# A change to a kernel

A Trainium2 kernel in raw Bass. Each change is traced through the code before it is run; then its result is given, and at the end why.

## The inputs

From the reference program:

~~~python
D_MODEL = 2048
BATCH = 1
SEQ = 256
DEPTH = 1
CHUNK = 64
Q_BLOCK = 128
MIX_WIDTH = D_MODEL
ATTN_WIDTH = MIX_WIDTH // 2
RET_WIDTH = MIX_WIDTH - ATTN_WIDTH
ATTN_HEADS = 8
HEAD_DIM = ATTN_WIDTH // ATTN_HEADS
KV_HEADS = 2
KV_WIDTH = KV_HEADS * HEAD_DIM
IDX_HEADS = 16
IDX_DIM = 64
TOPK_MAX = 256
RET_HEADS = 8
RET_DK = RET_WIDTH // RET_HEADS
RET_DV = RET_WIDTH // RET_HEADS
ROT_BASE = 10000.0
N_GROUPS = 4
EXPERTS_PER_GROUP = 8
N_EXPERTS = N_GROUPS * EXPERTS_PER_GROUP
TOP_EXPERTS = 2
EXPERT_FF = D_MODEL // 4
EPS = 1e-6
IN_SPLITS = (ATTN_WIDTH, KV_WIDTH, KV_WIDTH,
             IDX_HEADS * IDX_DIM, IDX_DIM, IDX_HEADS,
             RET_WIDTH, RET_WIDTH, RET_WIDTH, RET_WIDTH)
IN_WIDTH = sum(IN_SPLITS)
kernel_name = "hybrid_dsa_retention_hmoe"
_drawn_inputs = setup_inputs
def setup_inputs(seed: int = 0) -> dict:
    key = jax.random.key(seed)
    ks = jax.random.split(key, 16)
    f32 = jnp.float32
    def nrm(k, shape, fan_in):
        return jax.random.normal(k, shape, f32) * (fan_in ** -0.5)
    def gain(k, shape):
        return 1.0 + 0.01 * jax.random.normal(k, shape, f32)
    return {
        "x": jax.random.normal(ks[0], (BATCH, SEQ, D_MODEL), f32),
        "norm1_g": gain(ks[1], (DEPTH, D_MODEL)),
        "w_in": nrm(ks[2], (DEPTH, D_MODEL, IN_WIDTH), D_MODEL),
        "q_norm_g": gain(ks[3], (DEPTH, HEAD_DIM)),
        "k_norm_g": gain(ks[4], (DEPTH, HEAD_DIM)),
        "idx_k_ln_w": gain(ks[5], (DEPTH, IDX_DIM)),
        "idx_k_ln_b": 0.01 * jax.random.normal(ks[6], (DEPTH, IDX_DIM), f32),
        "ret_norm_g": gain(ks[7], (DEPTH, RET_WIDTH)),
        "w_out": nrm(ks[8], (DEPTH, MIX_WIDTH, D_MODEL), MIX_WIDTH),
        "norm2_g": gain(ks[9], (DEPTH, D_MODEL)),
        "w_group": nrm(ks[10], (DEPTH, D_MODEL, N_GROUPS), D_MODEL),
        "w_router": nrm(ks[11], (DEPTH, N_GROUPS, D_MODEL, EXPERTS_PER_GROUP), D_MODEL),
        "w1": nrm(ks[12], (DEPTH, N_EXPERTS, D_MODEL, EXPERT_FF), D_MODEL),
        "w3": nrm(ks[13], (DEPTH, N_EXPERTS, D_MODEL, EXPERT_FF), D_MODEL),
        "w2": nrm(ks[14], (DEPTH, N_EXPERTS, EXPERT_FF, D_MODEL), EXPERT_FF),
    }
def setup_inputs(seed=0):
    import zlib
    import numpy as np
    out = dict(_drawn_inputs(seed))
    spreads = {}
    factors = {'q_norm_g': 5.297,
     'k_norm_g': 6.074,
     'idx_k_ln_b': 4.309,
     'ret_norm_g': 4.447,
     'norm2_g': 3.047}
    for name, (base, spread) in spreads.items():
        noise = np.random.default_rng([zlib.crc32(name.encode()), seed]).standard_normal(out[name].shape)
        drawn = base * np.exp(spread * noise) if base else spread * noise
        out[name] = __import__('jax').numpy.asarray(drawn.astype(out[name].dtype))
    for name, factor in factors.items():
        out[name] = (out[name] * factor).astype(out[name].dtype)
    return out
~~~

## The kernel

This version passes the check below. Parts that the changes do not touch are left out, as marked.

~~~python
import math
from contextlib import ExitStack
import numpy as np
import concourse.bass as bass
from concourse import mybir
F32 = mybir.dt.float32
F32R = mybir.dt.float32r
I32 = mybir.dt.int32
U32 = mybir.dt.uint32
ALU = mybir.AluOpType
ACT = mybir.ActivationFunctionType
AX = mybir.AxisListType.X
P = 128
SEQ, D = 256, 2048
TH = SEQ // P
C = D // P
CHUNK = 64
HEADS, HD, KV = 8, 128, 2
IH, ID = 16, 64
TOPK = min(256, SEQ // 4)
GROUPS, PER_GROUP = 4, 8
EXPERTS, FF = 32, 512
J = FF // P
EPS = 1e-6
IN_WIDTH = 1024 + 256 + 256 + 1024 + 64 + 16 + 4 * 1024
AQ, AK, AV, IQ, IK, IW, RQ, RK, RV, RG = 0, 1024, 1280, 1536, 2560, 2624, 2640, 3664, 4688, 5712
NB = 512
BLOCKS = 14
BW = 2 * -(-IN_WIDTH // (2 * BLOCKS))
SLOTS = 64
PAIRS = EXPERTS // 2
PASSES = SEQ // SLOTS
SENT, HIDDEN, OFF = -3.0e38, -1.0e38, -1.0e30
ORDER = [3, 4, 5, 0, 1, 2] + list(range(6, BLOCKS))
BLOCK_UNITS = 8
UNITS = BLOCK_UNITS * BLOCKS
RAW = 4
SPLIT = 4
RING = 12
OUT_CHUNK = 0
MOE_CHUNK = C
PAIR_CHUNKS = 24
IDENT, BEFORE, ONES, COS, SIN, REL, IOTA = 0, 128, 256, 384, 512, 640, 896
CONSTS = IOTA + SEQ
SSQ, RSTD, QKS, QKR, MU, VAR, M8, NEG, SUM, RCP, RETS, RETR, EPS_AT, SSQ2, RSTD2 = (
    0, 2, 4, 24, 44, 48, 52, 68, 84, 100, 116, 132, 148, 150, 154)
LOG_GAMMA = [math.log1p(-2.0 ** (-5 - h)) for h in range(HEADS)]
def chunk_slot(k):
    return (k + 8) % RING
def chunk_landed(k):
    return 16 * (k // RING + 1)
def build(nc, x, norm1_g, w_in, q_norm_g, k_norm_g, idx_k_ln_w, idx_k_ln_b, ret_norm_g, w_out,
          norm2_g, w_group, w_router, w1, w3, w2, consts, out):
    ctx = ExitStack()
    with ctx:
        def sb(name, shape, dt=F32):
            return ctx.enter_context(nc.sbuf_tensor(name, shape, dt))
        def sem(name):
            return ctx.enter_context(nc.semaphore(name))
        base = (nc.sbuf_base + 31) // 32 * 32
        ring = sb("ring", [P, RING, 2048])
        zT_hi, zT_lo, w_hi, w_lo = (
            nc.alloc_sbuf_tensor_at(name, [P, 4096], F32R, offset=base + i * 4 * 4096)
            for i, name in enumerate(("zT_hi", "zT_lo", "w_hi", "w_lo")))
        xs = sb("xs", [P, TH, D])
        flat = sb("flat", [P, TH * IN_WIDTH])
        buf_a = sb("buf_a", [P, 4096])
        buf_b = sb("buf_b", [P, 4096])
        const = sb("const", [P, CONSTS])
        st = sb("st", [P, 160])
        flag = sb("flag", [P, 1], I32)
        idx8 = sb("idx8", [P, TH, 2, 8], U32)
        p_t = sb("p_t", [P, 2, 512])
        ps = ctx.enter_context(nc.psum_tensor("ps", [P, 8, 512], F32))
        proj = flat[:, :].rearrange("p (t n) -> p t n", t=TH)
        ident = const[:, IDENT:IDENT + P]
        before = const[:, BEFORE:BEFORE + P]
        ones = const[:, ONES:ONES + P]
        iota = const[:, IOTA:IOTA + SEQ]
        z = buf_a[:, :].rearrange("p (t n) -> p t n", t=TH)
        zT = buf_b[:, :].rearrange("p (c t) -> p c t", c=C)
        g_row = flat[:, 0:D]
        g2_row = flat[:, RV:RV + D]
        rot = buf_a[:, 0:2048].rearrange("p (a h d) -> p a h d", a=4, h=HEADS)
        sq = buf_a[:, 0:2 * 1280].rearrange("p (t n) -> p t n", t=TH)
        gain_q = buf_a[:, 3328:3456]
        gain_k = buf_a[:, 3456:3584]
        ln_w = buf_a[:, 3584:3648]
        ln_b = buf_a[:, 3648:3712]
        ik_dup = buf_a[:, 3712:3968].rearrange("p (t n) -> p t n", t=TH)
        prob = buf_a[:, 2048:4096].rearrange("p (b h s) -> p b h s", b=4, h=2)
# ... lines 92 to 104 left out
        def mixedT(c, n=1):
            base = (IN_WIDTH if c % 8 >= 4 else 0) + (IQ if c >= HEADS else 0) + (c % 4) * SEQ
            return flat[:, base:base + n * SEQ]
        rb = IN_WIDTH + RV
# ... lines 109 to 123 left out
        posm = flat[:, rb + 1616:rb + 1680].rearrange("p (t e) -> p t e", t=TH)
        h_e = flat[:, 0:2048].rearrange("p (c s) -> p c s", c=C)
        y_sb = flat[:, 2048:4096]
        pick_p = flat[:, 6800:7056].rearrange("p (t e s) -> p t e s", t=TH, e=2)
        gate_p = flat[:, 7056:7312].rearrange("p (t e s) -> p t e s", t=TH, e=2)
        gate_T = flat[:, 7312:7568]
        e_sb = flat[:, 7568:8080]
        hm = flat[:, 8080:8592]
        hm_T = flat[:, 8592:9104].rearrange("p (j s) -> p j s", j=J)
        x_v = x.rearrange("b (t p) d -> (b t) p d", p=P)
        out_v = out.rearrange("b (t p) d -> (b t) p d", p=P)
        w_in_v = w_in.rearrange("l (p c) n -> (l p) c n", c=C)
        w_out_v = w_out.rearrange("l (c p) n -> p (l c) n", p=P)
        w1_v = w1.rearrange("l e (p c) f -> (l e) p (c f)", c=C)
        w3_v = w3.rearrange("l e (p c) f -> (l e) p (c f)", c=C)
        w2_v = w2.rearrange("l e (p j) n -> (l e) p (j n)", j=J)
        landed = [sem(f"landed{i}") for i in range(RING)]
        x_in = [sem("x_in0"), sem("x_in1")]
        const_in, g1_in, gains_in = sem("const_in"), sem("g1_in"), sem("gains_in")
        ret_gain_in, g2_in, router_in = sem("ret_gain_in"), sem("g2_in"), sem("router_in")
        stored = sem("stored")
        ring_used = sem("ring_used")
        raw_landed = [sem(f"raw_landed{i}") for i in range(RAW)]
        hi_done, lo_done = sem("hi_done"), sem("lo_done")
        unit_used = sem("unit_used")
        z_done, z_turned = sem("z_done"), sem("z_turned")
        zT_hi_done, zT_lo_done = sem("zT_hi_done"), sem("zT_lo_done")
        zT_by_act, zT_by_dve = sem("zT_by_act"), sem("zT_by_dve")
        ssq_done, root_done, rstd_ready = sem("ssq_done"), sem("root_done"), sem("rstd_ready")
        evacuated = sem("evacuated")
        qk_ssq, qk_root, qk_done = sem("qk_ssq"), sem("qk_root"), sem("qk_done")
        qk_squared, qk_scaled = sem("qk_squared"), sem("qk_scaled")
        ik_var, ik_root = sem("ik_var"), sem("ik_root")
        eps_set = sem("eps_set")
        index_ready, rotated, silu_exp, silu_done = sem("index_ready"), sem("rotated"), sem("silu_exp"), sem("silu_done")
        bank_full, act_freed, dve_freed = sem("bank_full"), sem("act_freed"), sem("dve_freed")
        relu_read = sem("relu_read")
        scored, exp_done, prob_ready = sem("scored"), sem("exp_done"), sem("prob_ready")
# ... lines 162 to 175 left out
        def s(*us):
            return [("s", u, "dve") for u in us]
        def a(kind, *what):
            return [(kind, w, "act") for w in what]
# ... lines 180 to 188 left out
        def freed(n):
            who = uses[n][2]
            signal = {"act": act_freed, "dve": dve_freed, "inner": inner_ready}[who]
            return signal, sum(1 for w in uses[:n + 1] if w[2] == who)
        def bank(kind, what):
            return ps[:, 4 + number[(kind, what)] % 4, :]
        def zT_part(k):
            return zT[:, k % 4 * 4:k % 4 * 4 + 4, k // 4 * P:(k // 4 + 1) * P]
        def block_cols(pos):
            col = ORDER[pos] * BW
            return col, min(BW, IN_WIDTH - col)
        def unit(u):
            pos, e = u // BLOCK_UNITS, u % BLOCK_UNITS
            return pos, (2 * e, 2 * e + 1), block_cols(pos)[1]
        def split(buf, u):
            return buf[:, (u % SPLIT) * 1024:(u % SPLIT) * 1024 + 2 * unit(u)[2]]
        def raw(u):
            n = 2 * unit(u)[2]
            return ring[:, 8 + u // 2 % RAW, (u % 2) * n:(u % 2 + 1) * n]
        def width(th):
            return (th + 1) * P
        block = ctx.enter_context(nc.Block())
        @block.sync
        def _(sp):
            sp.dma_start(xs[:, 0, :], x_v[0]).then_inc(x_in[0], 16)
            sp.dma_start(xs[:, 1, :], x_v[1]).then_inc(x_in[1], 16)
            for q in range(UNITS // 2):
                if q >= RAW:
                    sp.wait_ge(lo_done, 2 * (q - RAW) + 2)
                at = ring[:, 8 + q % RAW, :]
                cq = q % 4
                col, n = block_cols(q // 4)
                sp.dma_start(at[:, 0:4 * n].rearrange("p (c n) -> p c n", c=4),
                             w_in_v[:, 4 * cq:4 * cq + 4, col:col + n]).then_inc(raw_landed[q % RAW], 16)
            def load(k, dst, src, wait):
                if wait is not None:
                    sp.wait_ge(ring_used, wait)
                sp.dma_start(dst, src).then_inc(landed[chunk_slot(k)], 16)
            for k in range(C):
                slot = chunk_slot(k)
                if k < 4:
                    sp.wait_ge(lo_done, UNITS - 6 + 2 * k)
                elif k == 4:
                    sp.wait_ge(unit_used, UNITS)
                nh, c = k // 8, k % 8 * 2
                load(k, ring[:, slot, :].rearrange("p (c n) -> p c n", c=2),
                     w_out_v[:, c:c + 2, nh * 1024:(nh + 1) * 1024], k - RING + 1 if k >= RING else None)
            def pair(it, number):
                for n in range(PAIR_CHUNKS):
                    k = MOE_CHUNK + n
                    if n < 16:
                        q, m = n // 4, n % 4
                        src = (w1_v if m < 2 else w3_v)[bass.ds(number * 2 + m % 2, 1), :, q * 2048:(q + 1) * 2048]
                    else:
                        q, m = (n - 16) // 2, n % 2
                        src = w2_v[bass.ds(number * 2 + m, 1), :, q * 2048:(q + 1) * 2048]
                    load(k, ring[:, chunk_slot(k), :], src.rearrange("o p n -> (o p) n"),
                         it * PAIR_CHUNKS + (k - RING + 1))
            def store(base):
                for i in range(4):
                    sp.wait_ge(added, base + 2 * i + 2)
                    th, cols = i // 2, slice(i % 2 * 1024, (i % 2 + 1) * 1024)
                    sp.dma_start(out_v[th][:, cols], xs[:, th, cols]).then_inc(stored, 16)
            with sp.Fori(0, PAIRS) as it:
                pair(it, it)
            sp.wait_ge(flag_ready, 1)
            over = sp.value_load(flag[0:1, 0:1], min_val=0, max_val=1)
            with sp.If(over > 0):
                with sp.Fori(1, PASSES) as pass_:
                    with sp.Fori(0, PAIRS) as number:
                        pair(pass_ * PAIRS + number, number)
                store(8 * (PASSES * PAIRS + 1))
            with sp.Else():
                store(8 * (PAIRS + 1))
            sp.wait_ge(stored, 16 * 4)
        @block.gpsimd
        def _(pool):
            pool.dma_start(g_row, norm1_g.partition_broadcast(P).rearrange("p l n -> p (l n)")).then_inc(g1_in, 16)
            pool.dma_start(const[:, :], consts).then_inc(const_in, 16)
            pool.wait_ge(z_turned, 8)
            for dst, src in ((gain_q, q_norm_g), (gain_k, k_norm_g), (ln_w, idx_k_ln_w), (ln_b, idx_k_ln_b)):
                pool.dma_start(dst, src.partition_broadcast(P).rearrange("p l n -> p (l n)")).then_inc(gains_in, 16)
            pool.wait_ge(gains_in, 64)
            for th in range(TH):
                pool.wait_ge(qk_scaled, th + 1)
                a_q = proj[:, th, AQ:AK].rearrange("p (h d) -> p h d", d=HD)
                a_k = proj[:, th, AK:AV].rearrange("p (h d) -> p h d", d=HD)
                pool.tensor_tensor(a_q, a_q, gain_q.unsqueeze(1).broadcast_to([P, HEADS, HD]), ALU.mult)
                pool.tensor_tensor(a_k, a_k, gain_k.unsqueeze(1).broadcast_to([P, KV, HD]), ALU.mult).then_inc(qk_done, 1)
            n = 0
            pool.wait_ge(const_in, 16)
            for part, blocks in ((RQ, 8), (RK, 10)):
                pool.wait_ge(evacuated, 2 * blocks)
                for th in range(TH):
                    v = proj[:, th, part:part + 1024].rearrange("p (h a d) -> p h a d", h=HEADS, a=2)
                    cos = const[:, COS + th * 64:COS + th * 64 + 64].unsqueeze(1).broadcast_to([P, HEADS, 64])
                    sin = const[:, SIN + th * 64:SIN + th * 64 + 64].unsqueeze(1).broadcast_to([P, HEADS, 64])
                    pool.tensor_tensor(rot[:, 0], v[:, :, 0, :], cos, ALU.mult)
                    pool.tensor_tensor(rot[:, 1], v[:, :, 1, :], sin, ALU.mult)
                    pool.tensor_tensor(rot[:, 2], v[:, :, 0, :], sin, ALU.mult)
                    pool.tensor_tensor(rot[:, 3], v[:, :, 1, :], cos, ALU.mult).then_inc(pool_order, 1)
                    n += 1
                    pool.wait_ge(pool_order, n)
                    pool.tensor_tensor(v[:, :, 0, :], rot[:, 0], rot[:, 1], ALU.subtract)
                    pool.tensor_tensor(v[:, :, 1, :], rot[:, 2], rot[:, 3], ALU.add).then_inc(rotated, 1)
                    pool.wait_ge(rotated, n)
            pool.wait_ge(bank_full, number[("o", 7)] + 1)
            pool.dma_start(gain_r, ret_norm_g.partition_broadcast(P).rearrange("p l n -> p (l n)")).then_inc(ret_gain_in, 16)
            pool.wait_ge(ret_ready, 1)
            pool.dma_start(g2_row, norm2_g.partition_broadcast(P).rearrange("p l n -> p (l n)")).then_inc(g2_in, 16)
            pool.dma_start(stage_g, w_group.rearrange("l (p c) g -> (l p) c g", c=C)).then_inc(router_in, 16)
            for g in range(GROUPS):
                pool.dma_start(stage_r[:, g], w_router[0, g].rearrange("(p c) e -> p c e", c=C)).then_inc(router_in, 16)
            pool.wait_ge(logits_done, 1)
            pool.memset(y_sb, 0.0).then_inc(y_ready, 4)
            pool.memset(gate_T, 0.0).then_inc(gate_T_ready, 1)
        @block.scalar
        def _(act):
            def norm_root(dst, src, n, signal):
                nc.scalar.activation(dst, src, ACT.Sqrt, bias=st[:, EPS_AT:EPS_AT + 1], scale=1.0 / n).then_inc(signal, 1)
            act.wait_ge(eps_set, 1)
            for th in range(TH):
                act.wait_ge(x_in[th], 16)
                nc.scalar.activation(buf_b[:, th * D:(th + 1) * D], xs[:, th, :], ACT.Square,
                                     accum_out=st[:, SSQ + th:SSQ + th + 1]).then_inc(ssq_done, 1)
            act.wait_ge(ssq_done, TH)
            norm_root(st[:, RSTD:RSTD + TH], st[:, SSQ:SSQ + TH], D, root_done)
            for k in range(8):
                act.wait_ge(z_turned, k + 1)
                nc.scalar.copy(zT_hi[:, k * 512:(k + 1) * 512], ps[:, k, :]).then_inc(zT_hi_done, 1)
            def round_unit(u):
                act.wait_ge(raw_landed[u // 2 % RAW], 16 * (u // 2 // RAW + 1))
                if u >= SPLIT:
                    act.wait_ge(unit_used, u - SPLIT + 1)
                nc.scalar.copy(split(w_hi, u), raw(u)).then_inc(hi_done, 1)
            def evacuate(pos):
                col, n = block_cols(pos)
                act.wait_ge(unit_used, BLOCK_UNITS * (pos + 1))
                for th in range(TH):
                    nc.scalar.activation(proj[:, th, col:col + n], ps[:, 2 * (pos % 2) + th, 0:n], ACT.Copy,
                                         scale=st[:, RSTD + th:RSTD + th + 1]).then_inc(evacuated, 1)
            def take(kind, what, dst, extra=None, func=None):
                act.wait_ge(bank_full, number[(kind, what)] + 1)
                if extra is not None:
                    act.wait_ge(*extra)
                src = bank(kind, what)
                src = src[:, 0:dst.shape[-1]] if len(dst.shape) == 2 else src
                if func is None:
                    nc.scalar.copy(dst, src).then_inc(act_freed, 1)
                else:
                    nc.scalar.activation(dst, src, func).then_inc(act_freed, 1)
            def flat2(ap):
                return ap.rearrange("p c t -> p (c t)")
            dots = [(th, jj, par) for th, jn in ((0, 2), (1, 4)) for jj in range(jn) for par in range(2)]
            def relus(*ns):
                for n in ns:
                    take("dots", dots[n], relu[:, n % 4, :], (relu_read, n - 3) if n >= 4 else None, ACT.Relu)
            def exps(*us):
                for u in us:
                    th = units[u][0]
                    act.wait_ge(scored, u + 1)
                    for b in range(2):
                        p_u = prob[:, u % 4, b, 0:width(th)]
                        last = nc.scalar.activation(p_u, p_u, ACT.Exp, bias=st[:, NEG + 2 * u + b:NEG + 2 * u + b + 1],
                                                    accum_out=st[:, SUM + 2 * u + b:SUM + 2 * u + b + 1])
                    last.then_inc(exp_done, 1)
            def take_pt(*us):
                for u in us:
                    if u >= 2:
                        act.wait_ge(bank_full, number[("o", u - 2)] + 1)
                    take("pt", u, p_t[:, u % 2, 0:2 * width(units[u][0])])
            def take_o(*us):
                for u in us:
                    th, pr = units[u]
                    act.wait_ge(bank_full, number[("o", u)] + 1)
                    nc.scalar.copy(mixedT(2 * pr, 2).rearrange("p (h t) -> p h t", h=2)[:, :, th * P:(th + 1) * P],
                                   bank("o", u)[:, 0:2 * P].rearrange("p (h t) -> p h t", h=2)).then_inc(act_freed, 1)
            def decays(*hs):
                for hh in hs:
                    if hh >= 4:
                        act.wait_ge(inner_ready, hh - 3)
                    nc.scalar.activation(decay[:, hh % 4, :], const[:, REL:REL + 256], ACT.Exp,
                                         scale=LOG_GAMMA[hh]).then_inc(decay_ready, 1)
            act.wait_ge(rstd_ready, 1)
            for u in range(UNITS):
                round_unit(u)
                if u % BLOCK_UNITS == 3 and u >= BLOCK_UNITS + 3:
                    evacuate(u // BLOCK_UNITS - 1)
                if u == 29:
                    act.wait_ge(ik_var, 1)
                    norm_root(st[:, VAR:VAR + 2], st[:, MU + 2:MU + 4], ID, ik_root)
                if u == 32:
                    take("ik", 0, ikT)
                    for k in range(3):
                        take("iq", k, flat2(iqT[:, 2 * k:2 * k + 2, :]))
                if u == 35:
# ... lines 385 to 396 left out
                if u == 57:
                    act.wait_ge(qk_ssq, 2)
                    norm_root(st[:, QKR:QKR + 20], st[:, QKS:QKS + 20], HD, qk_root)
                if u == 62:
                    take("ak", 0, flat2(akT))
# ... lines 402 to 440 left out
            for th in range(TH):
                nc.scalar.activation(exp_g[:, th, :], proj[:, th, RG:RG + 1024], ACT.Exp, scale=-1.0).then_inc(silu_exp, 1)
            act.wait_ge(ret_ssq, 1)
            norm_root(st[:, RETR:RETR + 16], st[:, RETS:RETS + 16], HD, ret_root)
            for k in range(4):
                take("rt", k, mixedT(HEADS + 2 * k, 2))
            for i in range(4):
                nh, th = i // 2, i % 2
                act.wait_ge(x2_done, 2 * i + 2)
                nc.scalar.activation(buf_b[:, i * 1024:(i + 1) * 1024], xs[:, th, nh * 1024:(nh + 1) * 1024], ACT.Square,
                                     accum_out=st[:, SSQ2 + i:SSQ2 + i + 1]).then_inc(ssq_done, 1)
            act.wait_ge(rstd_ready, 2)
            norm_root(st[:, RSTD2:RSTD2 + TH], st[:, SSQ2:SSQ2 + TH], D, root_done)
            for k in range(0, 8, 2):
                act.wait_ge(z_turned, 8 + k + 1)
                nc.scalar.copy(zT_part(k), ps[:, k, :].rearrange("p (c t) -> p c t", c=4)).then_inc(zT_by_act, 1)
            for th in range(TH):
                act.wait_ge(g_max, th + 1)
# ... lines 459 to 464 left out
            def gathered(g):
                for j in range(4):
                    act.wait_ge(gather_done, g * 4 + (j + 1))
                    nc.scalar.copy(h_e[:, 4 * j:4 * j + 4, :].rearrange("p c s -> p (c s)"),
                                   ps[:, 2 + j % 2, :]).then_inc(h_e_ready, 1)
            act.wait_ge(ring_used, C)
            gathered(0)
            def pair(it, more=True):
                act.wait_ge(ring_used, it * PAIR_CHUNKS + (MOE_CHUNK + 16))
                nc.scalar.activation(e_sb, ps[:, 0, :], ACT.Exp, scale=-1.0).then_inc(e_done, 1)
                if more:
                    gathered(it + 1)
                act.wait_ge(hm_turned, it + 1)
                nc.scalar.copy(hm_T.rearrange("p j s -> p (j s)"), ps[:, 2, :]).then_inc(hm_T_ready, 1)
                act.wait_ge(gate_turned, it + 2)
                nc.scalar.copy(gate_T, ps[:, 3, 0:2 * P]).then_inc(gate_T_ready, 1)
                act.wait_ge(ring_used, it * PAIR_CHUNKS + (MOE_CHUNK + PAIR_CHUNKS))
                for n in range(4):
                    nc.scalar.copy(y_sb[:, n * NB:(n + 1) * NB], ps[:, 4 + n, :]).then_inc(y_ready, 1)
            with act.Fori(0, PAIRS - 1) as it:
                pair(it)
# ... lines 486 to 494 left out
        def _(v):
            order = [0]
            def ordered(ins):
                order[0] += 1
                ins.then_inc(dve_order, 1)
                v.wait_ge(dve_order, order[0])
            V = nc.vector
            V.memset(st[:, EPS_AT:EPS_AT + 1], EPS).then_inc(eps_set, 1)
            def gained(g, th, q0, q1):
                V.tensor_tensor(z[:, th, :].rearrange("p (c q) -> p c q", c=C)[:, :, q0:q1],
                                xs[:, th, 16 * q0:16 * q1].rearrange("p (q c) -> p c q", c=C),
                                g[:, 16 * q0:16 * q1].rearrange("p (q c) -> p c q", c=C), ALU.mult).then_inc(z_done, 1)
            v.wait_ge(g1_in, 16)
            for th in range(TH):
                v.wait_ge(x_in[th], 16)
                gained(g_row, th, 0, P)
            v.wait_ge(root_done, 1)
            V.reciprocal(st[:, RSTD:RSTD + TH], st[:, RSTD:RSTD + TH]).then_inc(rstd_ready, 1)
            for k in range(8):
                v.wait_ge(zT_hi_done, k + 1)
                V.tensor_tensor(zT_lo[:, k * 512:(k + 1) * 512], ps[:, k, :],
                                zT_hi[:, k * 512:(k + 1) * 512].bitcast(F32), ALU.subtract).then_inc(zT_lo_done, 1)
            def rest_unit(u):
                v.wait_ge(hi_done, u + 1)
                V.tensor_tensor(split(w_lo, u), raw(u), split(w_hi, u).bitcast(F32), ALU.subtract).then_inc(lo_done, 1)
            ik = proj[:, :, IK:IK + ID]
            iw = proj[:, :, IW:IW + IH]
            heads = HEADS + KV
            def centre_ik():
                v.wait_ge(evacuated, 6)
                ordered(V.tensor_reduce(st[:, MU:MU + 2], ik, AX, ALU.add))
                ordered(V.tensor_scalar(st[:, MU:MU + 2], st[:, MU:MU + 2], 1.0 / ID, None, ALU.mult))
                ordered(V.tensor_tensor(ik, ik, st[:, MU:MU + 2].unsqueeze(2).broadcast_to([P, TH, ID]), ALU.subtract))
                sq_i = sq[:, 0, 0:TH * ID].rearrange("p (t d) -> p t d", t=TH)
                ordered(V.tensor_tensor(sq_i, ik, ik, ALU.mult))
                V.tensor_reduce(st[:, MU + 2:MU + 4], sq_i, AX, ALU.add).then_inc(ik_var, 1)
                v.wait_ge(ik_var, 1)
                ordered(V.tensor_scalar(iw, iw, IH ** -0.5 * ID ** -0.5, None, ALU.mult))
            def finish_ik():
                v.wait_ge(ik_root, 1)
                v.wait_ge(gains_in, 64)
                ordered(V.reciprocal(st[:, VAR:VAR + 2], st[:, VAR:VAR + 2]))
                for th in range(TH):
                    ordered(V.scalar_tensor_tensor(ik[:, th], ik[:, th], st[:, VAR + th:VAR + th + 1], ln_w,
                                                   ALU.mult, ALU.mult))
                    V.tensor_tensor(ik_dup[:, th, 0:ID], ik[:, th], ln_b, ALU.add)
                    V.tensor_tensor(ik_dup[:, th, ID:2 * ID], ik[:, th], ln_b, ALU.add).then_inc(index_ready, 1)
                ordered(V.memset(score, 0.0))
            def qk_squares(th):
                v.wait_ge(qk_squared, th + 1)
                V.tensor_reduce(st[:, QKS + heads * th:QKS + heads * (th + 1)],
                                sq[:, th, :].rearrange("p (h d) -> p h d", d=HD), AX, ALU.add).then_inc(qk_ssq, 1)
            def qk_scale(th):
                if th == 0:
                    v.wait_ge(qk_root, 1)
                    ordered(V.reciprocal(st[:, QKR:QKR + 20], st[:, QKR:QKR + 20]))
                part = proj[:, th, AQ:AV].rearrange("p (h d) -> p h d", d=HD)
                r = st[:, QKR + heads * th:QKR + heads * (th + 1)]
                V.tensor_tensor(part, part, r.unsqueeze(2).broadcast_to([P, heads, HD]), ALU.mult).then_inc(qk_scaled, 1)
# ... lines 554 to 568 left out
            def hide():
                for th in range(TH):
                    w = width(th)
                    last = V.memset(score[0:CHUNK, th, w - CHUNK:w], HIDDEN)
                ordered(last)
            def choose(rounds):
                for _ in range(rounds):
                    for th in range(TH):
                        last = V.max(st[:, M8 + 8 * th:M8 + 8 * th + 8], score[:, th, 0:width(th)])
                    ordered(last)
                    for th in range(TH):
                        sc = score[:, th, 0:width(th)]
                        last = V.match_replace(sc, st[:, M8 + 8 * th:M8 + 8 * th + 8], sc, SENT)
                    ordered(last)
            def mask():
                for th in range(TH):
                    w = width(th)
                    last = V.tensor_scalar(bias[:, th, 0:w], score[:, th, 0:w], SENT, OFF, ALU.is_gt, ALU.mult)
                ordered(last)
            def scores(*us):
                for u in us:
# ... lines 590 to 599 left out
                    m = st[:, NEG + 2 * u:NEG + 2 * u + 2]
                    ordered(V.tensor_reduce(m, p_u, AX, ALU.max))
                    V.tensor_scalar(m, m, -1.0, None, ALU.mult).then_inc(scored, 1)
            def probs(*us):
                for u in us:
                    w = width(units[u][0])
                    v.wait_ge(exp_done, u + 1)
                    r = st[:, RCP + 2 * u:RCP + 2 * u + 2]
                    ordered(V.reciprocal(r, st[:, SUM + 2 * u:SUM + 2 * u + 2]))
                    p_u = prob[:, u % 4, :, 0:w]
                    V.tensor_tensor(p_u, p_u, r.unsqueeze(2).broadcast_to([P, 2, w]), ALU.mult).then_inc(prob_ready, 1)
            def inners(*hs):
                for hh in hs:
                    v.wait_ge(decay_ready, hh + 1)
                    v.wait_ge(bank_full, number[("rs", hh)] + 1)
                    b = bank("rs", hh)
                    V.scalar_tensor_tensor(inner[:, hh, 0:256], b[:, 0:256], HD ** -0.5, decay[:, hh % 4, 0:256],
                                           ALU.mult, ALU.mult)
                    V.scalar_tensor_tensor(inner[:, hh, 256:384], b[:, 256:384], HD ** -0.5,
                                           decay[:, hh % 4, 0:128], ALU.mult, ALU.mult).then_inc(inner_ready, 1)
            for u in range(UNITS):
                rest_unit(u)
                if u == 28:
                    centre_ik()
                if u == 30:
                    finish_ik()
                if u == 36:
                    index_scores(0, 1)
                if u == 39:
                    index_scores(2, 3, 4, 5)
                if u == 42:
                    index_scores(6, 7, 8, 9)
# ... lines 632 to 700 left out
            second_half(1)
            v.wait_ge(ssq_done, TH + 4)
            V.tensor_tensor(st[:, SSQ2:SSQ2 + TH], st[:, SSQ2:SSQ2 + TH], st[:, SSQ2 + TH:SSQ2 + 2 * TH],
                            ALU.add).then_inc(rstd_ready, 1)
            v.wait_ge(root_done, 2)
            ordered(V.reciprocal(st[:, RSTD2:RSTD2 + TH], st[:, RSTD2:RSTD2 + TH]))
            for k in range(1, 8, 2):
                v.wait_ge(z_turned, 8 + k + 1)
                V.tensor_copy(zT_part(k), ps[:, k, :].rearrange("p (c t) -> p c t", c=4)).then_inc(zT_by_dve, 1)
            v.wait_ge(logits_done, 1)
# ... lines 711 to 763 left out
            def slots(src, g):
                pass_, pr = (g >> 4) & (PASSES - 1), g & (PAIRS - 1)
                it = iota[:, bass.ds(pass_ * SLOTS, SLOTS)].unsqueeze(1).unsqueeze(1).broadcast_to([P, TH, 2, SLOTS])
                col = src[:, :, bass.ds(pr * 2, 2)].unsqueeze(3).broadcast_to([P, TH, 2, SLOTS])
                return it, col
            rstd2 = st[:, RSTD2:RSTD2 + TH].unsqueeze(2).unsqueeze(3).broadcast_to([P, TH, 2, SLOTS])
            def pick_tokens(g):
                it, col = slots(posm, g)
                V.tensor_tensor(pick_p, col, it, ALU.is_equal).then_inc(pick_raw, 1)
                v.wait_ge(pick_raw, g + 1)
                V.tensor_tensor(pick_p, pick_p, rstd2, ALU.mult).then_inc(pick_ready, 1)
            pick_tokens(0)
            def pair(it, more=True):
# ... lines 777 to 787 left out
                v.wait_ge(silu_step, it * 3 + 1)
                V.reciprocal(e_sb, e_sb).then_inc(silu_step, 1)
                v.wait_ge(silu_step, it * 3 + 2)
                V.tensor_tensor(e_sb, e_sb, ps[:, 0, :], ALU.mult).then_inc(silu_step, 1)
# ... lines 792 to 794 left out
            def add_scattered(it):
                for s in range(8):
                    v.wait_ge(scattered, it * 8 + (s + 1))
                    th, n = s // 4, s % 4
                    xo = xs[:, th, n * NB:(n + 1) * NB]
                    V.tensor_tensor(xo, xo, ps[:, 3 - s % 2, :], ALU.add).then_inc(added, 1)
            with v.Fori(0, PAIRS - 1) as it:
# ... lines 802 to 807 left out
                with v.Fori(PAIRS, PASSES * PAIRS - 1) as it:
                    pair(it)
                pair(PASSES * PAIRS - 1, more=False)
                add_scattered(PASSES * PAIRS)
            with v.Else():
                add_scattered(PAIRS)
        @block.tensor
        def _(pe):
            mm = nc.tensor.matmul
            def turn_z():
                for k in range(8):
                    for cc in range(2):
                        for th in range(TH):
                            c = 2 * k + cc
                            last = nc.tensor.transpose(ps[:, k, (2 * cc + th) * P:(2 * cc + th + 1) * P],
                                                       z[:, th, c * P:(c + 1) * P], ident)
                    last.then_inc(z_turned, 1)
            pe.wait_ge(const_in, 16)
            pe.wait_ge(z_done, TH)
            turn_z()
            zh = zT_hi[:, :].rearrange("p (c t) -> p c t", c=C)
            zl = zT_lo[:, :].rearrange("p (c t) -> p c t", c=C)
            def project(u):
                pos, chunks, n = unit(u)
                if pos == 0:
                    pe.wait_ge(zT_lo_done, max(TH, u + 1))
                elif u % BLOCK_UNITS == 0:
                    if pos == 1:
                        pe.wait_ge(zT_lo_done, 4)
                    else:
                        pe.wait_ge(evacuated, TH * (pos - 1))
                pe.wait_ge(lo_done, u + 1)
                for i, c in enumerate(chunks):
                    wh = split(w_hi, u)[:, i * n:(i + 1) * n]
                    wl = split(w_lo, u)[:, i * n:(i + 1) * n]
                    for th in range(TH):
                        b = ps[:, 2 * (pos % 2) + th, 0:n]
                        t = slice(th * P, (th + 1) * P)
                        mm(b, zh[:, c, t], wh, start=(c == 0), stop=False)
                        mm(b, zh[:, c, t], wl, start=False, stop=False)
                        last = mm(b, zl[:, c, t], wh, start=False, stop=(c == C - 1))
                last.then_inc(unit_used, 1)
            def fill(kind, what):
                n = number[(kind, what)]
                if n >= 4:
                    pe.wait_ge(*freed(n - 4))
                return ps[:, 4 + n % 4, :]
            def turn(kind, what, pieces):
                b = fill(kind, what)
                for i, piece in enumerate(pieces):
                    last = nc.tensor.transpose(b[:, i * P:(i + 1) * P], piece, ident)
                last.then_inc(bank_full, 1)
            def head_pair(part, k):
                return [proj[:, th, part + hh * HD:part + (hh + 1) * HD] for hh in (2 * k, 2 * k + 1) for th in range(TH)]
# ... lines 862 to 873 left out
            def scores(*us):
                for u in us:
                    th, pr = units[u]
                    pe.wait_ge(*freed(number[("aq", pr)]))
                    b = fill("s", u)
                    for k in range(2):
                        last = mm(b[:, k * 256:k * 256 + width(th)], aqT[:, 2 * pr + k, th * P:(th + 1) * P],
                                  akT[:, pr // 2, 0:width(th)], start=True, stop=True)
                    last.then_inc(bank_full, 1)
# ... lines 883 to 903 left out
            def ret_scores(*hs):
                for hh in hs:
                    b = fill("rs", hh)
                    mm(b[:, 0:256], rkT[:, hh, 0:P], rqT[:, hh, :], start=True, stop=True)
                    mm(b[:, 256:384], rkT[:, hh, P:2 * P], rqT[:, hh, P:2 * P], start=True, stop=True).then_inc(bank_full, 1)
# ... lines 909 to 977 left out
            for k in range(C):
# ... lines 979 to 986 left out
                for cc in range(2):
                    c = 2 * cp + cc
                    for th in range(TH):
                        for n in range(2):
                            last = mm(ps[:, 4 * nh + 2 * th + n, :], mixedT(c)[:, th * P:(th + 1) * P],
                                      ring[:, slot, cc * 1024 + n * NB:cc * 1024 + (n + 1) * NB],
                                      start=(c == 0), stop=(c == C - 1))
                last.then_inc(ring_used, 1)
            def turn_z2(k):
                th = k // 4
                for cc in range(4):
                    c = k % 4 * 4 + cc
                    last = nc.tensor.transpose(ps[:, k, cc * P:(cc + 1) * P], z[:, th, c * P:(c + 1) * P], ident)
                last.then_inc(z_turned, 1)
            def logits(k):
                th = k // 4
                pe.wait_ge(zT_by_act, k // 2 + 1)
                if k % 2:
                    pe.wait_ge(zT_by_dve, k // 2 + 1)
                for cc in range(4):
                    c = k % 4 * 4 + cc
                    last = mm(ps[:, 0, th * 36:th * 36 + 36], zT[:, c, th * P:(th + 1) * P], gates_w[:, c, :],
                              start=(c == 0), stop=(c == C - 1))
                return last
            pe.wait_ge(z_done, TH + 3)
            pe.wait_ge(x2_done, 8)
            for k in range(4):
                turn_z2(k)
            pe.wait_ge(z_done, TH + 4)
            for k in range(4, 8):
                turn_z2(k)
                logits(k - 4)
            for k in range(4, 8):
                last = logits(k)
            last.then_inc(logits_done, 1)
            pe.wait_ge(sel_ready, 1)
            mm(ps[:, 1, 0:32], before, sel[:, 0, :], start=True, stop=True)
            mm(ps[:, 1, 32:64], ones, sel[:, 0, :], start=True, stop=False)
# ... lines 1025 to 1027 left out
            def gather(g, waits):
                pe.wait_ge(pick_ready, g + 1)
                for j in range(4):
                    waits(j)
                    for c in range(4 * j, 4 * j + 4):
                        for th in range(TH):
                            last = mm(ps[:, 2 + j % 2, (c % 4) * P:(c % 4 + 1) * P], z[:, th, c * P:(c + 1) * P],
                                      pick_p[:, th].rearrange("p e s -> p (e s)"), start=(th == 0), stop=(th == TH - 1))
                    last.then_inc(gather_done, 1)
            def wait_copied(base):
                def waits(j):
                    if j >= 2:
                        pe.wait_ge(h_e_ready, base + (j - 1))
                return waits
            gather(0, wait_copied(0))
            def scatter(it):
                pe.wait_ge(y_ready, it * 4 + 4)
                pe.wait_ge(gate_T_ready, it + 1)
                for s in range(8):
                    if s >= 2:
                        pe.wait_ge(added, it * 8 + (8 + s - 1))
                    th, n = s // 4, s % 4
                    mm(ps[:, 3 - s % 2, :], gate_T[:, th * P:(th + 1) * P], y_sb[:, n * NB:(n + 1) * NB],
                       start=True, stop=True).then_inc(scattered, 1)
            def landed_now(it, n):
                k = MOE_CHUNK + n
                pe.wait_ge(landed[chunk_slot(k)], it * (16 * PAIR_CHUNKS // RING) + chunk_landed(k))
                return ring[:, chunk_slot(k), :]
# ... lines 1056 to 1068 left out
                def waits(j):
                    if j < 2:
                        pe.wait_ge(added, it * 8 + (16 - j))
                    else:
                        pe.wait_ge(h_e_ready, it * 4 + (4 + j - 1))
# ... lines 1074 to 1114 left out
                def waits(j):
                    if j == 0:
                        pe.wait_ge(added, PAIRS * 8 + 8)
                    elif j == 1:
                        pe.wait_ge(gate_T_ready, PAIRS + 1)
                    else:
                        pe.wait_ge(h_e_ready, PAIRS * 4 + (j - 1))
# ... lines 1122 to 1136 left out
    for th in range(TH):
# ... lines 1138 to 1144 left out
NAMES = ["x", "norm1_g", "w_in", "q_norm_g", "k_norm_g", "idx_k_ln_w", "idx_k_ln_b", "ret_norm_g", "w_out",
         "norm2_g", "w_group", "w_router", "w1", "w3", "w2"]
def kernel(**inputs):
# ... lines 1148 to 1152 left out
    args = [nc.dram_tensor(name, a.shape, F32, kind="ExternalInput").ap() for name, a in arrays.items()]
    out = nc.dram_tensor("out_dram", [1, SEQ, D], F32, kind="ExternalOutput").ap()
# ... lines 1155 to 1158 left out
~~~

## The check

Each version is built for the chip and then run in the instruction-level simulator with its race detector on. The run must end, and the outputs must be finite and agree with the reference within bounds. A version can fail by a data race, a semaphore race, a deadlock, NaN or inf, wrong values, a read of memory that it has not written, or a refusal by the build. The simulator fills memory that was never written with NaN and refuses most reads of bytes that still belong to an earlier tile. The race detector takes semaphore waits and drains, with what follows from them, as order. Queue order serves between TensorE's matmuls and transposes, except in the row-tile case below; on another engine it does not order a compute instruction's write after an earlier compute instruction's read, whatever the distance. It also counts as data races, when nothing orders them, two engines on one PSUM bank and 32-partition quadrant, reads included; two matmuls from different row tiles of one tiling mode into one bank and quadrant; and two Pool instructions in which different Q7 cores both read or both write the same 16 partitions, the cores being counted from each operand's start partition. A wait on an engine's compute instruction covers its earlier compute instructions. Most reads of SBUF or PSUM bytes last written under another tensor's name are refused, padding included.

## Change 1, to the kernel above

~~~diff
--- before.py
+++ after.py
@@ -36,6 +36,8 @@
 UNITS = BLOCK_UNITS * BLOCKS
 RAW = 4
 SPLIT = 4
+X_PARTS = 4
+X_COLS = D // X_PARTS
 RING = 12
 OUT_CHUNK = 0
 MOE_CHUNK = C
@@ -71,6 +73,8 @@
         flag = sb("flag", [P, 1], I32)
         idx8 = sb("idx8", [P, TH, 2, 8], U32)
         p_t = sb("p_t", [P, 2, 512])
+        g_rows = sb("g_rows", [C, P])
+        g_col = sb("g_col", [P, C])
         ps = ctx.enter_context(nc.psum_tensor("ps", [P, 8, 512], F32))
         proj = flat[:, :].rearrange("p (t n) -> p t n", t=TH)
         ident = const[:, IDENT:IDENT + P]
@@ -79,7 +83,6 @@
         iota = const[:, IOTA:IOTA + SEQ]
         z = buf_a[:, :].rearrange("p (t n) -> p t n", t=TH)
         zT = buf_b[:, :].rearrange("p (c t) -> p c t", c=C)
-        g_row = flat[:, 0:D]
         g2_row = flat[:, RV:RV + D]
         rot = buf_a[:, 0:2048].rearrange("p (a h d) -> p a h d", a=4, h=HEADS)
         sq = buf_a[:, 0:2 * 1280].rearrange("p (t n) -> p t n", t=TH)
@@ -130,16 +133,17 @@
         e_sb = flat[:, 7568:8080]
         hm = flat[:, 8080:8592]
         hm_T = flat[:, 8592:9104].rearrange("p (j s) -> p j s", j=J)
-        x_v = x.rearrange("b (t p) d -> (b t) p d", p=P)
         out_v = out.rearrange("b (t p) d -> (b t) p d", p=P)
-        w_in_v = w_in.rearrange("l (p c) n -> (l p) c n", c=C)
+        x_t = x.rearrange("b (t p) d -> p (b t) d", p=P)
+        w_in_v = w_in.rearrange("l (c p) n -> p (l c) n", p=P)
         w_out_v = w_out.rearrange("l (c p) n -> p (l c) n", p=P)
         w1_v = w1.rearrange("l e (p c) f -> (l e) p (c f)", c=C)
         w3_v = w3.rearrange("l e (p c) f -> (l e) p (c f)", c=C)
         w2_v = w2.rearrange("l e (p j) n -> (l e) p (j n)", j=J)
         landed = [sem(f"landed{i}") for i in range(RING)]
-        x_in = [sem("x_in0"), sem("x_in1")]
-        const_in, g1_in, gains_in = sem("const_in"), sem("g1_in"), sem("gains_in")
+        x_in = [sem(f"x_in{i}") for i in range(X_PARTS)]
+        ident_in, const_in, g1_in, gains_in = sem("ident_in"), sem("const_in"), sem("g1_in"), sem("gains_in")
+        g_turned, g_ready = sem("g_turned"), sem("g_ready")
         ret_gain_in, g2_in, router_in = sem("ret_gain_in"), sem("g2_in"), sem("router_in")
         stored = sem("stored")
         ring_used = sem("ring_used")
@@ -149,7 +153,7 @@
         z_done, z_turned = sem("z_done"), sem("z_turned")
         zT_hi_done, zT_lo_done = sem("zT_hi_done"), sem("zT_lo_done")
         zT_by_act, zT_by_dve = sem("zT_by_act"), sem("zT_by_dve")
-        ssq_done, root_done, rstd_ready = sem("ssq_done"), sem("root_done"), sem("rstd_ready")
+        warmed, ssq_done, root_done, rstd_ready = sem("warmed"), sem("ssq_done"), sem("root_done"), sem("rstd_ready")
         evacuated = sem("evacuated")
         qk_ssq, qk_root, qk_done = sem("qk_ssq"), sem("qk_root"), sem("qk_done")
         qk_squared, qk_scaled = sem("qk_squared"), sem("qk_scaled")
@@ -210,9 +214,16 @@
         block = ctx.enter_context(nc.Block())
         @block.sync
         def _(sp):
-            sp.dma_start(xs[:, 0, :], x_v[0]).then_inc(x_in[0], 16)
-            sp.dma_start(xs[:, 1, :], x_v[1]).then_inc(x_in[1], 16)
+            def load_x(i):
+                cols = slice(i * X_COLS, (i + 1) * X_COLS)
+                sp.dma_start(xs[:, :, cols], x_t[:, :, cols]).then_inc(x_in[i], 16)
+            load_x(0)
+            sp.dma_start(ident, consts[:, IDENT:IDENT + P]).then_inc(ident_in, 16)
+            sp.dma_start(g_rows[:, :], norm1_g.rearrange("l (c p) -> (l c) p", p=P)).then_inc(g1_in, 16)
             for q in range(UNITS // 2):
+                if q == 1:
+                    for i in range(1, X_PARTS):
+                        load_x(i)
                 if q >= RAW:
                     sp.wait_ge(lo_done, 2 * (q - RAW) + 2)
                 at = ring[:, 8 + q % RAW, :]
@@ -263,11 +274,10 @@
             sp.wait_ge(stored, 16 * 4)
         @block.gpsimd
         def _(pool):
-            pool.dma_start(g_row, norm1_g.partition_broadcast(P).rearrange("p l n -> p (l n)")).then_inc(g1_in, 16)
-            pool.dma_start(const[:, :], consts).then_inc(const_in, 16)
             pool.wait_ge(z_turned, 8)
             for dst, src in ((gain_q, q_norm_g), (gain_k, k_norm_g), (ln_w, idx_k_ln_w), (ln_b, idx_k_ln_b)):
                 pool.dma_start(dst, src.partition_broadcast(P).rearrange("p l n -> p (l n)")).then_inc(gains_in, 16)
+            pool.dma_start(const[:, P:CONSTS], consts[:, P:CONSTS]).then_inc(const_in, 16)
             pool.wait_ge(gains_in, 64)
             for th in range(TH):
                 pool.wait_ge(qk_scaled, th + 1)
@@ -307,15 +317,18 @@
             def norm_root(dst, src, n, signal):
                 nc.scalar.activation(dst, src, ACT.Sqrt, bias=st[:, EPS_AT:EPS_AT + 1], scale=1.0 / n).then_inc(signal, 1)
             act.wait_ge(eps_set, 1)
-            for th in range(TH):
-                act.wait_ge(x_in[th], 16)
+            nc.scalar.activation(st[:, RSTD:RSTD + 1], st[:, EPS_AT:EPS_AT + 1], ACT.Sqrt).then_inc(warmed, 1)
+            act.wait_ge(g_turned, 1)
+            nc.scalar.copy(g_col[:, :], ps[:, 7, 0:C]).then_inc(g_ready, 1)
+            act.wait_ge(g_ready, 1)
+            def round_z(k):
+                act.wait_ge(z_turned, k + 1)
+                for c in (2 * k, 2 * k + 1):
+                    nc.scalar.activation(zT_hi[:, c * 256:(c + 1) * 256], ps[:, k, c % 2 * 256:(c % 2 + 1) * 256],
+                                         ACT.Copy, scale=g_col[:, c:c + 1]).then_inc(zT_hi_done, 1)
+            def square_x(th):
                 nc.scalar.activation(buf_b[:, th * D:(th + 1) * D], xs[:, th, :], ACT.Square,
                                      accum_out=st[:, SSQ + th:SSQ + th + 1]).then_inc(ssq_done, 1)
-            act.wait_ge(ssq_done, TH)
-            norm_root(st[:, RSTD:RSTD + TH], st[:, SSQ:SSQ + TH], D, root_done)
-            for k in range(8):
-                act.wait_ge(z_turned, k + 1)
-                nc.scalar.copy(zT_hi[:, k * 512:(k + 1) * 512], ps[:, k, :]).then_inc(zT_hi_done, 1)
             def round_unit(u):
                 act.wait_ge(raw_landed[u // 2 % RAW], 16 * (u // 2 // RAW + 1))
                 if u >= SPLIT:
@@ -369,9 +382,20 @@
                         act.wait_ge(inner_ready, hh - 3)
                     nc.scalar.activation(decay[:, hh % 4, :], const[:, REL:REL + 256], ACT.Exp,
                                          scale=LOG_GAMMA[hh]).then_inc(decay_ready, 1)
-            act.wait_ge(rstd_ready, 1)
             for u in range(UNITS):
+                if u < 8:
+                    round_z(u)
                 round_unit(u)
+                if u in (5, 6):
+                    for i in range(X_PARTS):
+                        act.wait_ge(x_in[i], 16)
+                    square_x(u - 5)
+                if u == 7:
+                    act.wait_ge(ssq_done, TH)
+                    act.wait_ge(warmed, 1)
+                    norm_root(st[:, RSTD:RSTD + TH], st[:, SSQ:SSQ + TH], D, root_done)
+                if u == 11:
+                    act.wait_ge(rstd_ready, 1)
                 if u % BLOCK_UNITS == 3 and u >= BLOCK_UNITS + 3:
                     evacuate(u // BLOCK_UNITS - 1)
                 if u == 29:
@@ -504,16 +528,13 @@
                 V.tensor_tensor(z[:, th, :].rearrange("p (c q) -> p c q", c=C)[:, :, q0:q1],
                                 xs[:, th, 16 * q0:16 * q1].rearrange("p (q c) -> p c q", c=C),
                                 g[:, 16 * q0:16 * q1].rearrange("p (q c) -> p c q", c=C), ALU.mult).then_inc(z_done, 1)
-            v.wait_ge(g1_in, 16)
-            for th in range(TH):
-                v.wait_ge(x_in[th], 16)
-                gained(g_row, th, 0, P)
-            v.wait_ge(root_done, 1)
-            V.reciprocal(st[:, RSTD:RSTD + TH], st[:, RSTD:RSTD + TH]).then_inc(rstd_ready, 1)
-            for k in range(8):
-                v.wait_ge(zT_hi_done, k + 1)
-                V.tensor_tensor(zT_lo[:, k * 512:(k + 1) * 512], ps[:, k, :],
-                                zT_hi[:, k * 512:(k + 1) * 512].bitcast(F32), ALU.subtract).then_inc(zT_lo_done, 1)
+            v.wait_ge(g_ready, 1)
+            def rest_z(k):
+                v.wait_ge(zT_hi_done, 2 * k + 2)
+                for c in (2 * k, 2 * k + 1):
+                    V.scalar_tensor_tensor(zT_lo[:, c * 256:(c + 1) * 256], ps[:, k, c % 2 * 256:(c % 2 + 1) * 256],
+                                           g_col[:, c:c + 1], zT_hi[:, c * 256:(c + 1) * 256].bitcast(F32),
+                                           ALU.mult, ALU.subtract).then_inc(zT_lo_done, 1)
             def rest_unit(u):
                 v.wait_ge(hi_done, u + 1)
                 V.tensor_tensor(split(w_lo, u), raw(u), split(w_hi, u).bitcast(F32), ALU.subtract).then_inc(lo_done, 1)
@@ -618,7 +639,12 @@
                     V.scalar_tensor_tensor(inner[:, hh, 256:384], b[:, 256:384], HD ** -0.5,
                                            decay[:, hh % 4, 0:128], ALU.mult, ALU.mult).then_inc(inner_ready, 1)
             for u in range(UNITS):
+                if u < 8:
+                    rest_z(u)
                 rest_unit(u)
+                if u == 8:
+                    v.wait_ge(root_done, 1)
+                    V.reciprocal(st[:, RSTD:RSTD + TH], st[:, RSTD:RSTD + TH]).then_inc(rstd_ready, 1)
                 if u == 28:
                     centre_ik()
                 if u == 30:
@@ -814,27 +840,29 @@
         @block.tensor
         def _(pe):
             mm = nc.tensor.matmul
-            def turn_z():
-                for k in range(8):
-                    for cc in range(2):
-                        for th in range(TH):
-                            c = 2 * k + cc
-                            last = nc.tensor.transpose(ps[:, k, (2 * cc + th) * P:(2 * cc + th + 1) * P],
-                                                       z[:, th, c * P:(c + 1) * P], ident)
-                    last.then_inc(z_turned, 1)
-            pe.wait_ge(const_in, 16)
-            pe.wait_ge(z_done, TH)
-            turn_z()
+            def turn_x(k):
+                pe.wait_ge(x_in[k // 2], 16)
+                if k == 7:
+                    pe.wait_ge(g_ready, 1)
+                for cc in range(2):
+                    for th in range(TH):
+                        c = 2 * k + cc
+                        last = nc.tensor.transpose(ps[:, k, (2 * cc + th) * P:(2 * cc + th + 1) * P],
+                                                   xs[:, th, c * P:(c + 1) * P], ident)
+                last.then_inc(z_turned, 1)
+            pe.wait_ge(ident_in, 16)
+            pe.wait_ge(g1_in, 16)
+            nc.tensor.transpose(ps[:, 7, 0:C], g_rows[:, :], const[0:C, IDENT:IDENT + C]).then_inc(g_turned, 1)
+            for k in range(8):
+                turn_x(k)
             zh = zT_hi[:, :].rearrange("p (c t) -> p c t", c=C)
             zl = zT_lo[:, :].rearrange("p (c t) -> p c t", c=C)
             def project(u):
                 pos, chunks, n = unit(u)
                 if pos == 0:
-                    pe.wait_ge(zT_lo_done, max(TH, u + 1))
+                    pe.wait_ge(zT_lo_done, max(4, 2 * u + 2))
                 elif u % BLOCK_UNITS == 0:
-                    if pos == 1:
-                        pe.wait_ge(zT_lo_done, 4)
-                    else:
+                    if pos > 1:
                         pe.wait_ge(evacuated, TH * (pos - 1))
                 pe.wait_ge(lo_done, u + 1)
                 for i, c in enumerate(chunks):
@@ -1008,11 +1036,11 @@
                     last = mm(ps[:, 0, th * 36:th * 36 + 36], zT[:, c, th * P:(th + 1) * P], gates_w[:, c, :],
                               start=(c == 0), stop=(c == C - 1))
                 return last
-            pe.wait_ge(z_done, TH + 3)
+            pe.wait_ge(z_done, 3)
             pe.wait_ge(x2_done, 8)
             for k in range(4):
                 turn_z2(k)
-            pe.wait_ge(z_done, TH + 4)
+            pe.wait_ge(z_done, 4)
             for k in range(4, 8):
                 turn_z2(k)
                 logits(k - 4)
~~~

### Trace

**1. The hunks, in order.**
- Constants: `X_PARTS = 4`, `X_COLS = 512`.
- SBUF: adds `g_rows` [16,128] and `g_col` [128,16]; drops the view `g_row`.
- Views: `x_t` puts both token halves in one pattern; `w_in_v` goes from `(p c)` to `(c p)`.
- Semaphores: four `x_in`, plus `ident_in`, `g_turned`, `g_ready`, `warmed`.
- SP: x in four column parts, identity and gain rows loaded after part 0.
- Pool: the rest of `const` is loaded after `z_turned` 8.
- ACT: a warming Sqrt, `g_col` from bank 7, `round_z` and `square_x` inside the unit loop, a later `rstd_ready` wait.
- DVE: `rest_z` in the loop, reciprocal at u=8.
- PE: transposes raw x and the gain; waits on `zT_lo_done` and `z_done` are renumbered.

**2. Space.** Bytes per partition: ring 98304, xs 16384, flat 2·6736·4 = 53888, buf_a and buf_b 32768, const 4608, st 640, flag 32 padded, idx8 128, p_t 4096. The sum is 210848. `g_rows` adds 512 and `g_col` 64, giving 211424. The Trainium skill's SBUF page gives 224 KiB less 16 KiB of scratch, 212992, so 1568 bytes remain for `nc.sbuf_base`, whose value is not printed. The growth is 576 bytes; a refusal would need more than 1568 bytes reserved beyond the scratch. A small doubt stays.

**3. Does the contraction order still match?** `w_in_v` chunk c, partition p is now row 128c+p. `turn_x` takes `xs[:, th, c*P:(c+1)*P]`, so its output partition p is feature 128c+p. The gain is `g_rows[c,p] = g[128c+p]`, transposed to `g_col[p,c]`. For c=0, 7 and 15 all three agree. The PSUM column is `(2*cc+th)*128`; ACT reads `c%2*256` over 256 columns and writes `c*256`, which `zh` reads as (c,t). The layouts match.

**4. Is the gain transpose legal and ordered?** Input is [16,128], identity `const[0:16, 0:16]`, output [128,16] fp32 in bank 7. PE waits `ident_in` 16 and `g1_in` 16, each met by one DMA. ACT waits `g_turned` 1, copies bank 7, raises `g_ready`. Could `turn_x(7)` overwrite bank 7 too early or meet this K=16 instruction across row tiles? `if k == 7: pe.wait_ge(g_ready, 1)` orders it after both the transpose and the read. The other transposes use banks 0 to 6. ACT and DVE each wait `g_ready` before using `g_col`.

**5. x arrival.** Part i holds columns 512i to 512i+511, chunks 4i to 4i+3. `turn_x(k)` uses chunks 2k and 2k+1 and waits `x_in[k//2]`: k=0,1 use part 0; k=3 uses chunks 6,7 in part 1; k=7 uses 14,15 in part 3. `square_x` waits all four. Each part has its own semaphore, so no two DMAs share a count.

**6. PSUM reuse.** `round_z(k)` raises `zT_hi_done` twice; `rest_z(k)` waits 2k+2, so both ACT reads of bank k are finished before DVE reads that bank. DVE raises `zT_lo_done` twice per k. `project(0)` writes banks 0 and 1 and waits max(4,2)=4, which covers k=0 and k=1. `project(3)` waits 8, covering chunks 6 and 7; `project(7)` waits 16. Does removing the pos 1 wait expose banks 2 and 3? PE passed 16 at u=7 already, so all eight staging banks are drained, including 4 to 7 used by later fills.

**7. Can the interleaving deadlock?** PE first does eight `turn_x`, which, besides ACT's `g_ready` at k=7, need only x, ident and g. SP issues those without waits: its first lo_done wait is at q=4, after the x parts at q=1. ACT runs round_z(0), unit 0, round_z(1), unit 1 up to unit 3 with no `unit_used` wait. DVE then reaches `zT_lo_done` 4 and `lo_done` 1, so project(0) runs. At u=4 ACT waits `unit_used` 1, available. At u=7 it waits 4: project(3) needs lo 8 and `lo_done` 4, both from u≤3. No cycle.

**8. The root path.** ACT does `norm_root` after unit 7; DVE waits `root_done` after unit 8, which needs ACT unit 8 and `unit_used` 5. ACT waits `rstd_ready` at u=11, after round_unit(11), which waits `unit_used` 8; project(7) does not depend on the root. `evacuate(0)` follows that wait in the same trip. The first root is in place before use. The warming Sqrt writes RSTD from the set EPS cell, and `act.wait_ge(warmed, 1)` precedes the second write of RSTD.

**9. Operands of `rest_z`.** One tensor input is PSUM, the other `zT_hi` in SBUF, with a [P,1] fp32 pointer scalar. This respects the single PSUM tensor input of VectorE. It computes x·g minus the rounded hi, output F32R in SBUF. ACT's Copy with a pointer scale is the form `evacuate` uses. A slight difference in product rounding between the engines would land in the low part.

**10. Waits lost with the removed blocks.** DVE no longer waits x_in, yet it later writes xs. PE reads of xs reach it through `z_turned`, ACT and `zT_hi_done`; ACT square reads through `root_done`. buf_b scratch is followed by ACT's wait on `ssq_done` 2, and DVE by `root_done`. buf_a no longer holds the first z, so the gain DMAs have no earlier reader there.

**11. z_done.** The two first-half increments are gone, and both late waits dropped by TH=2: 3 and 4. The printed waits are consistent; the increments sit in `second_half`, left out.

**12. const columns from 128.** Pool's rotations wait `const_in` 16 and raise `rotated`. PE `before`/`ones` and DVE `iota` come much later, behind retention work that needs the rotated q and k. The ACT reader is `decays`, reading REL. Is it ordered after the DMA? Formerly PE's `const_in` wait covered it; now cover comes only if ACT first takes something downstream of `rotated`. `gains_in` 64 and `qk_done` do not cover this DMA. The call sites of `decays` are left out, so their place against the rotated takes cannot be settled. Retention scores need rqT and rkT, which makes that order plausible.

**13. Raw ring and split slots.** `raw_landed`, the SP wait on `lo_done` and `unit_used` are unchanged. DVE's w_lo overwrite follows `hi_done`, which ACT raises after `unit_used` u-3. Six semaphores more is small against the 256 on the core, of which some are reserved.

**14. Weighing.** No printed line yields a failure. The riskiest new access is `turn_x(7)` over the gain in bank 7, closed by `pe.wait_ge(g_ready, 1)`. What remains is the unseen position of `decays` against `const_in`, a possible race, then the narrow SBUF margin. The forecast is a pass.

Verdict before the run: it passes the check (chance of passing: 77 in 100).

### Result

The version passed the check. It also gave the right result on a Trainium2 chip.

## Why change 1 passed

A near version failed with a data race:

~~~text
PsumBankConflict: PSUM bank conflict (core 0): DVE READ(ps) and the earlier Activation READ(ps) both use PSUM bank 0, partitions 0-31, and nothing orders them: the earlier instruction is Activation instruction #4 and engine DVE is only synchronized with Activation instructions through #3.
Prior Instruction I-590 : ACT Activation out=[dt.float32r@zT_hi_49_set+256:[[4096, 128], [1, 256]]] in=[dt.float32@ps_set+256:[[4096, 128], [1, 256]], 0, dt.float32@g_col_set+1:[[16, 128], [1, 1]], 0] func=ActivationFunctionType.Copy  update:S[zT_hi_done]++1
[cut]
~~~

From that version to this one:

~~~diff
--- before.py
+++ after.py
@@ -531,6 +531,6 @@
             v.wait_ge(g_ready, 1)
             def rest_z(k):
+                v.wait_ge(zT_hi_done, 2 * k + 2)
                 for c in (2 * k, 2 * k + 1):
-                    v.wait_ge(zT_hi_done, c + 1)
                     V.scalar_tensor_tensor(zT_lo[:, c * 256:(c + 1) * 256], ps[:, k, c % 2 * 256:(c % 2 + 1) * 256],
                                            g_col[:, c:c + 1], zT_hi[:, c * 256:(c + 1) * 256].bitcast(F32),
~~~

The easiest place to break is the handover of each PSUM bank from ACT to DVE. Bank k holds chunks 2k and 2k+1, and `round_z(k)` now reads it in two ACT instructions, each raising `zT_hi_done` once. `rest_z(k)` then reads the same bank in two DVE instructions. Here `v.wait_ge(zT_hi_done, 2 * k + 2)` stands before both, so ACT has left the bank first.

The near version waited `c + 1` inside the loop. For c=0 that is 1, so DVE could read columns 0 to 255 of bank 0 while ACT read columns 256 to 511. The message names this: Activation #4 has `ps_set+256`, `zT_hi_49_set+256` and `g_col_set+1`, which is chunk 1. DVE was synchronized through #3. The printed ACT order is the warming Sqrt, the `g_col` copy, chunk 0, chunk 1, which matches. The data dependence was met; the bank rule was not.

The rule comes from the message and the check: two engines on one bank and 32-partition quadrant need order, reads included. The Trainium skill's PSUM page measures ScalarE reads against VectorE reads colliding even on disjoint columns. PE's writes into banks 0 and 1 are held by `max(4, 2 * u + 2)`, which is 4 at u=0.

The trace in hindsight. The forecast was right. Step 6 decided it: it counts two raises per bank and closes the DVE read on 2k+2, the exact difference from the near version. Its 4, 8 and 16 for `project(0)`, `project(3)` and `project(7)` recount correctly. Step 14 named `turn_x(7)` as the riskiest access instead, although the near run broke at the step 6 place. 

Step 12 left the place of `decays` against `const_in` open, its call sites being left out; the pass shows no race reported there. Step 2 left 1568 bytes for an unprinted `nc.sbuf_base`; 210848 + 576 = 211424 recounts, and the build accepted it. Step 11 rested on increments in `second_half`, left out; the pass supports waits of 3 and 4.

To carry over. When one engine's read of a PSUM bank is split into several instructions and another engine then reads that bank, check that the second engine waits for the last of them, not just for the one whose columns or result it needs.
